# A change to a kernel

A Trainium2 kernel in raw Bass. Each change is traced through the code before it is run; then its result is given, and at the end why.

## The inputs

From the reference program:

~~~python
D_MODEL = 2048
BATCH = 1
SEQ = 256
DEPTH = 1
BRANCH_WIDTH = 1024
N_BRANCH = 3
GLA_HEADS = 4
GLA_DK = 128
GLA_DV = 256
GLA_RANK = 16
GLA_TAU = 16.0
GLA_CHUNK = 64
SWA_Q_HEADS = 16
SWA_KV_HEADS = 2
SWA_HEAD_DIM = 64
SWA_WINDOW = 128
MOBA_HEADS = 8
MOBA_HEAD_DIM = 128
MOBA_BLOCK = 256
MOBA_TOPK = 3
MOBA_Q_CHUNK = 16
DEEPNORM_ALPHA = (2 * DEPTH) ** 0.25
DEEPNORM_BETA = (8 * DEPTH) ** -0.25
LN_EPS = 1e-5
RMS_EPS = 1e-6
IN_SPLITS = (
    GLA_HEADS * GLA_DK, GLA_HEADS * GLA_DK, GLA_HEADS * GLA_DV, GLA_RANK, BRANCH_WIDTH,
    SWA_Q_HEADS * SWA_HEAD_DIM, SWA_KV_HEADS * SWA_HEAD_DIM, SWA_KV_HEADS * SWA_HEAD_DIM, BRANCH_WIDTH,
    MOBA_HEADS * MOBA_HEAD_DIM, MOBA_HEADS * MOBA_HEAD_DIM, MOBA_HEADS * MOBA_HEAD_DIM, BRANCH_WIDTH,
    N_BRANCH * D_MODEL,
)
VALUE_SEGMENTS = (2, 7, 11)
D_IN = sum(IN_SPLITS)
_first_inputs = first_inputs
_narrow_inputs = first_inputs
MIX_WIDTH = D_MODEL
CONV_CH = MIX_WIDTH // 2
CONV_GROUPS = 8
CHUNK = 64
def setup_inputs(seed=0):
    out = dict(first_inputs(seed))
    for name, value in second_inputs(seed + 1).items():
        if name != "x":
            out[name + "_2"] = value
    for name, value in third_inputs(seed + 2).items():
        if name != "x":
            out[name + "_3"] = value
    return out
def setup_inputs(seed=0):
    import zlib
    import numpy as np
    out = dict(_drawn_inputs(seed))
    spreads = {}
    factors = {'swa_sinks': 3.647, 'b_i_3': 6.288}
    for name, (base, spread) in spreads.items():
        noise = np.random.default_rng([zlib.crc32(name.encode()), seed]).standard_normal(out[name].shape)
        drawn = base * np.exp(spread * noise) if base else spread * noise
        out[name] = __import__('jax').numpy.asarray(drawn.astype(out[name].dtype))
    for name, factor in factors.items():
        out[name] = (out[name] * factor).astype(out[name].dtype)
    return out
~~~

## The kernel

This version passes the check below. Parts that the changes do not touch are left out, as marked.

~~~python
import math
from contextlib import ExitStack, contextmanager
import concourse.bass as bass
from concourse import mybir
import numpy as np
F32 = mybir.dt.float32
F32R = mybir.dt.float32r
I32 = mybir.dt.int32
ALU = mybir.AluOpType
ACT = mybir.ActivationFunctionType
AX = mybir.AxisListType.X
ds = bass.ds
P = 128
S = 256
D = 2048
KT = D // P
CH = 2
TW = 512
RING = 4
AHEAD = RING - 1
# ... lines 21 to 62 left out
MERGE = KT // CH + BW // P // CH
# ... lines 64 to 69 left out
    def now(self, sem, k=0):
# ... lines 71 to 73 left out
    def next(self, sem, k=1):
# ... lines 75 to 86 left out
class Section:
    def __init__(self, n, chunks, first, tiles, u0):
        self.n, self.chunks, self.first, self.tiles, self.u0 = n, chunks, first, tuple(tiles), u0
    def more(self, it):
        return it * (2 * self.chunks // RING)
    def chunk(self, u, c):
        return self.first + (u ^ self.u0) * self.chunks + c
    def taken(self, t):
        u = (t + self.u0) % 2
        return u, self.tiles[u] + t // 2 + 1
def plan_weights():
    first = [("aqk", 2), ("av", 2), ("bq", 2), ("bkv", 1), ("cqk", 4), ("cv", 2), ("ag", 2), ("bg", 2),
             ("cg", 2), ("merge", 12), ("wo", 4)]
    second = [("cval", 2), ("cgate", 2), ("qkv", 6), ("z", 2), ("ba", 1), ("wout2", 4),
              ("gu", 2 * D_FF2 // TW), ("down2", 4)]
    third = [("qkm", 3), ("qi", 1), ("vm", 2), ("qkc", 2), ("vc", 1), ("qka", 3), ("va", 2), ("om", 2),
             ("wout3", 4), ("up3", D_FF3 // TW), ("down3", 4)]
    order = first + second + third
    tiles, plan, widths, landed, u0 = [0, 0], {}, [], [], 0
    for name, n in order:
        chunks = {"down2": D_FF2 // P // CH, "down3": D_FF3 // P // CH}.get(name, KT // CH)
        plan[name] = Section(n, chunks, len(widths), tiles, u0)
        total = n * (chunks + BW // P // CH) if name == "merge" else n * chunks
        for c in range(total):
            widths.append(WIDTHS.get(name, TW))
            before = landed[-RING] if len(landed) >= RING else 0
            landed.append(before + 16)
        if name == "merge":
            tiles = [t + n for t in tiles]
        else:
            tiles[u0] += (n + 1) // 2
            tiles[1 - u0] += n // 2
            u0 = (u0 + n) % 2
    return plan, widths, landed
def tiles_of(eng, sec, unroll=False, opens=False):
# ... lines 122 to 135 left out
def build(nc, I, out):
    plan, widths, landed = plan_weights()
    ctx = ExitStack()
    with ctx:
        free = [-(-nc.sbuf_base // 32) * 32]
        def sb(name, shape, dt=F32, at=None):
            if at is None:
                at = free[0]
                free[0] += -(-4 * int(np.prod(shape[1:])) // 32) * 32
            return nc.alloc_sbuf_tensor_at(name, shape, dt, offset=at)
        def sem(name):
            return ctx.enter_context(nc.semaphore(name))
        ring = sb("ring", [P, RING, CH, TW])
        w_hi = sb("w_hi", [P, RING, CH, TW], F32R)
        w_lo = sb("w_lo", [P, RING, CH, TW], F32R)
# ... lines 151 to 156 stand in the diff
        xtok_r = sb("xtok_r", [P, 2, D], F32R, xtok_at)
        ln_at = free[0]
        ln_gb = sb("ln_gb", [P, 2, D])
        ln_r = sb("ln_r", [P, 2 * D], F32R, ln_at)
        ARENA = 20480
        arena_at = free[0]
        arena = sb("arena", [P, ARENA])
        arena_r = sb("arena_r", [P, ARENA], F32R, arena_at)
        def rounded(name, at, *shape):
            return sb(name, [P, *shape], F32R, arena_at + 4 * at)
        y1_hi, y1_lo = rounded("y1_hi", 10240, 24, S), rounded("y1_lo", 0, 24, S)
        m_hi, m_lo = rounded("m_hi", 16384, KT, S), rounded("m_lo", 6144, KT, S)
        y_hi, y_lo = rounded("y_hi", 4096, KT, S), rounded("y_lo", 0, KT, S)
        h_hi, h_lo = rounded("h_hi", 16384, RING, CH, S), rounded("h_lo", 18432, RING, CH, S)
        ident_r = sb("ident_r", [P, P], F32R)
        ident = ident_r[:].bitcast(F32)
        ones = sb("ones", [P, P])
        upper = sb("upper", [P, S])
        causal = sb("causal", [P, 384])
        band = sb("band", [P, 384])
        causalT = sb("causalT", [P, 384])
        ndist = sb("ndist", [P, 384])
        levels = sb("levels", [P, 7, P])
        colp = sb("colp", [P, 8, R_ALL])
        bmc = sb("bmc", [P, 3, KT])
        small = sb("small", [P, 512])
        alrT = arena[0:G_RANK, 19456:19456 + S]
        gwu = arena[0:G_RANK, 19712:19712 + 512]
        alr_w = arena[:, 4096:4096 + KT * G_RANK].rearrange("p (k c) -> p k c", c=G_RANK)
        alr_hi, alr_lo = rounded("alr_hi", 4352, KT, G_RANK), rounded("alr_lo", 4608, KT, G_RANK)
        ps = ctx.enter_context(nc.psum_tensor("ps", [P, 8, 512], F32))
# ... lines 188 to 208 left out
        w_landed = [sem(f"w_landed{s}") for s in range(RING)]
        hi_ready = [sem(f"hi_ready{s}") for s in range(RING)]
        lo_ready = [sem(f"lo_ready{s}") for s in range(RING)]
        w_used = [sem(f"w_used{s}") for s in range(RING)]
# ... lines 213 to 215 left out
        tile_done = [sem(f"tile_done{u}") for u in range(2)]
        tile_free = [sem(f"tile_free{u}") for u in range(2)]
# ... lines 218 to 242 left out
        silu_ready, y_gated, m_split = sem("silu_ready"), sem("y_gated"), sem("m_split")
        logits_ready, logits_used = sem("logits_ready"), sem("logits_used")
        max_ready, exp_done, probs_ready = sem("max_ready"), sem("exp_done"), sem("probs_ready")
        probsT_ready, probsT_out, o_ready, o_used = sem("probsT_ready"), sem("probsT_out"), sem("o_ready"), sem("o_used")
        sq_ready, ss_ready, root_ready = sem("sq_ready"), sem("ss_ready"), sem("root_ready")
# ... lines 248 to 253 stand in the diff
        y1 = area(0, 24, S)
        mergedT = area(6144, KT, S)
        sig = ln_gb[:, 0, 0:4 * S].rearrange("p (a s) -> p a s", a=4)
        mtmp = ln_gb[:, 0, 4 * S:8 * S].rearrange("p (a s) -> p a s", a=4)
        a_qk, a_v = area(6144, 8, S), area(8192, 2, BW)
# ... lines 259 to 268 left out
        y2 = area(0, KT, S)
# ... lines 270 to 277 left out
        l2_sq, l2_rn = xT[:, 0:KT, :], area(12288, 16, S)
# ... lines 279 to 288 left out
        hid = area(0, D_FF3 // P, S)
        f_sg = area(16384, 2, 4, S)
# ... lines 291 to 298 left out
        y3 = area(0, KT, S)
# ... lines 300 to 305 left out
        kif_w = area(11264, KT, W_KIF)
        kif_hi, kif_lo = rounded("kif_hi", 14976, KT, W_KIF), rounded("kif_lo", 18944, KT, W_KIF)
# ... lines 308 to 370 left out
        def _(sp):
# ... lines 372 to 374 left out
            def load(g, more, pieces):
                if g >= RING:
                    sp.wait_ge(lo_ready[g % RING], g // RING + more)
                at = 0
                for src in pieces:
                    sp.dma_start(ring[:, g % RING, :, at:at + src.shape[1]], src.rearrange(row, p=P))\
                      .then_inc(w_landed[g % RING], 16)
                    at += src.shape[1]
            def rows(c):
                return slice(c * CH * P, (c + 1) * CH * P)
            def tile_loads(name, w, col, width=TW, second=None, after=None, order=None):
                sec = plan[name]
                for t, u, it in tiles_of(sp, sec):
                    at = held(col + t * width if second is None else col + (u ^ sec.u0) * second + it * width)
                    for c in range(sec.chunks):
                        load(sec.chunk(u, c), sec.more(it), [w[rows(c if order is None else order[c]), ds(at, width)]])
                        if after is not None and t == 0:
                            after(c)
            def parameters(c):
                if c == RING:
                    sp.wait_ge(table_zeroed, 1)
                if c < RING:
                    return
                for dst, src in params[5 * (c - RING):5 * (c - RING) + 5]:
                    sp.dma_start(dst, src).then_inc(par_landed, 16)
            def piece_loads(name, w, pieces):
                sec = plan[name]
                for c in range(sec.chunks):
                    load(sec.first + c, 0, [w[rows(c), col:col + width] for col, width in pieces])
# ... lines 404 to 414 left out
            with sp.Fori(0, 4) as j:
                for b in range(3):
                    gate_at = held(C_MG + b * D + j * TW)
                    branch_at = held(j * TW)
                    for c in range(MERGE):
                        g, more = sec.first + b * MERGE + c, j * (3 * MERGE // RING)
                        if c < sec.chunks:
                            load(g, more, [w[rows(c), ds(gate_at, TW)]])
                        elif c > sec.chunks:
                            load(g, more, [I["w_branch"][rows(b * (BW // P // CH) + c - sec.chunks), ds(branch_at, TW)]])
# ... lines 425 to 432 left out
            tile_loads("gu", I["w_gate_up_2"], 0, second=D_FF2)
            tile_loads("down2", I["w_down_2"], 0)
            w = I["w_in_3"]
            for col, width, at in ((C_KI, 72, 0), (C_IF, 12, 72)):
                sp.dma_start(kif_w[:, :, at:at + width], w[:, col:col + width].rearrange("(k p) c -> p k c", p=P))\
# ... lines 438 to 447 left out
            tile_loads("up3", I["w_up_3"], 0)
            tile_loads("down3", I["w_down_3"], 0)
            for c in range(4):
                sp.wait_ge(x_cols, 4 * 4 + c + 1)
                sp.dma_start(out.rearrange("(t p) c -> p t c", p=P)[:, :, c * TW:(c + 1) * TW],
                             xtok[:, :, c * TW:(c + 1) * TW]).then_inc(out_written, 16)
# ... lines 454 to 467 left out
        def _(pe):
            n = Count()
            def products(out, left, right, start, stop):
                first = pe.matmul(out, left[0], right[0], start=start, stop=False)
                pe.matmul(out, left[0], right[1], start=False, stop=False)
                return first, pe.matmul(out, left[1], right[0], start=False, stop=stop)
            def chunk(g, more):
                pe.wait_ge(lo_ready[g % RING], g // RING + 1 + more)
            def tile(kind, u, g, more, chunks, src, width, opens=None, side=None):
                for c in range(chunks):
                    s = (g + c) % RING
                    if opens is not None:
                        normed, base = opens
                        if c in (2, 4):
                            transpose_x(range(c + 2, c + 4), normed)
# ... lines 483 to 488 stand in the diff
                            if kind == "F":
                                out, go = ps[:, 2 * u + e // 2, (e % 2) * S:(e % 2) * S + S], go and e % 2 == 0
                                end = end and (e % 2 == 1 or e == width // P - 1)
                                wv = [v[:, s, k, e * P:(e + 1) * P] for v in (w_hi, w_lo)]
                                first, last = products(out, wv, [v[:, k, :] for v in x], go, end)
                            else:
                                out = ps[:, 2 * u + e, 0:width]
                                wv = [v[:, s, k, 0:width] for v in (w_hi, w_lo)]
                                first, last = products(out, [v[:, k, e * P:(e + 1) * P] for v in x], wv, go, end)
                            if k == 0 and e == 0 and g + c > 0:
                                first.then_inc(w_used[(g + c - 1) % RING], 1)
                    if c == chunks - 1:
                        last.then_inc(tile_done[u], 1)
                    if side is not None:
                        next(side)
            def stationary(hi, lo, at=0):
                return lambda c, s: [v[:, at + c * CH:at + (c + 1) * CH, :] for v in (hi, lo)]
            def project(name, kind, src=stationary(x_hi, x_lo), width=TW, side=None):
                sec = plan[name]
# ... lines 508 to 520 stand in the diff
                def src(c, s):
                    pe.wait_ge(y_part, parts(c))
                    return stationary(y_hi, y_lo)(c, s)
                return src
            def project_pieces(name, ops, side=None):
                sec = plan[name]
# ... lines 527 to 529 left out
                pe.wait_ge(tile_free[u], sec.tiles[u])
                for c in range(sec.chunks):
                    g = sec.first + c
                    chunk(g, 0)
                    for k in range(CH):
                        x = [v[:, c * CH + k, :] for v in (x_hi, x_lo)]
                        banks = set()
                        for kind, col, m, bank, at in ops:
                            w = [v[:, g % RING, k, col:col + m] for v in (w_hi, w_lo)]
                            for e in range(1 if kind == "F" else 2):
                                go = c == 0 and k == 0 and bank not in banks
                                end = c == sec.chunks - 1 and k == CH - 1 and (kind, col, e) == closes[bank]
                                if kind == "F":
                                    first, last = products(ps[0:m, bank, at:at + S], w, x, go, end)
                                else:
                                    first, last = products(ps[:, bank, at + e * m:at + e * m + m],
                                                           [v[:, e * P:(e + 1) * P] for v in x], w, go, end)
                                if not banks and k == 0 and g > 0:
                                    first.then_inc(w_used[(g - 1) % RING], 1)
                                banks.add(bank)
                    if c == sec.chunks - 1:
                        last.then_inc(tile_done[u], 1)
# ... lines 552 to 559 left out
            def transpose_x(groups, normed):
                for g in groups:
                    if g % 2 == 0 and normed:
# ... lines 563 to 624 left out
            def inputs_of(A):
                if A.kind == "swa":
                    pe.wait_ge(root_ready, n.next(root_ready, 2))
                    pe.wait_ge(tile_free[plan["bkv"].u0], plan["bkv"].taken(0)[1])
# ... lines 629 to 642 left out
            def taken(name):
                for t in range(plan[name].n):
                    u, count = plan[name].taken(t)
                    pe.wait_ge(tile_free[u], count)
# ... lines 647 to 788 left out
            def square_sums(src, heads, tiles):
                pe.wait_ge(sq_ready, n.next(sq_ready))
                for g in range(heads // 2):
                    if g >= 4:
                        pe.wait_ge(root_ready, n.next(root_ready))
                    for e in range(tiles):
                        v = src[:, 2 * g * tiles:(2 * g + 2) * tiles, :].rearrange("p (h e) s -> p h e s", e=tiles)
                        last = pe.matmul(ps[:, 4 + g % 4, :].rearrange("p (h s) -> p h s", h=2), ones[:], v[:, :, e, :],
                                         start=(e == 0), stop=(e == tiles - 1))
# ... lines 798 to 801 left out
            project_opening("aqk", False)
# ... lines 803 to 809 left out
            for k in range(KT):
                for i, (w, x) in enumerate(((alr_hi, x_hi), (alr_hi, x_lo), (alr_lo, x_hi))):
                    last = pe.matmul(ps[0:G_RANK, 6, 0:S], w[:, k, :], x[:, k, :], start=(k == 0 and i == 0),
                                     stop=(k == KT - 1 and i == 2))
# ... lines 814 to 816 left out
            project("bq", "F", side=side)
            project_pieces("bkv", [("F", 0, P, 0, 0), ("F", P, P, 0, S)], side)
            project("cqk", "F", side=side)
            project("cv", "T", side=side)
            project("ag", "F", side=side)
            project("bg", "F", side=side)
            project("cg", "F", side=side)
            sec = plan["merge"]
            with pe.Fori(0, 4) as j:
                for b in range(3):
                    it, g, more = 3 * j + b, sec.first + b * MERGE, j * (3 * MERGE // RING)
                    gate, branch = sec.u0, 1 - sec.u0
                    pe.wait_ge(tile_free[gate], sec.tiles[gate] + it)
                    tile("F", gate, g, more, sec.chunks, stationary(x_hi, x_lo), TW)
                    pe.wait_ge(tile_free[branch], sec.tiles[branch] + it)
                    pe.wait_ge(y_split, 2 * b + 2)
                    tile("F", branch, g + sec.chunks, more, MERGE - sec.chunks, stationary(y1_hi, y1_lo, 8 * b), TW)
            def merged(c, s):
                pe.wait_ge(m_split, c // 2 + 1)
                return stationary(m_hi, m_lo)(c, s)
            project("wo", "T", merged)
            project_opening("cval")
            project("cgate", "F")
            project("qkv", "F")
            project("z", "F")
# ... lines 842 to 846 left out
            project_pieces("ba", [("F", 0, 16, 0, 0)])
# ... lines 848 to 908 left out
            pe.wait_ge(fac_ready, n.next(fac_ready))
            for h in range(GD_H):
                o = ps[:, 4 + h // 2, (h % 2) * S:(h % 2 + 1) * S]
                pe.matmul(o, d_vn[:, 0, h * P:(h + 1) * P], d_at[:, h, 0:S], start=True, stop=False)
                last = pe.matmul(o[:, P:S], d_vn[:, 1, h * P:(h + 1) * P], d_at[:, h, S:384], start=False, stop=True)
# ... lines 914 to 920 stand in the diff
            project_opening("qkm", side=side)
            project("qi", "F", side=side)
            project("vm", "T", width=384, side=side)
            project("qkc", "F", side=side)
            project("vc", "T", side=side)
            project("qka", "F", side=side)
            project("va", "T", width=384, side=side)
            project("om", "F", width=384, side=side)
            def mixed(c, s):
                pe.wait_ge(y_part, n.now(y_part) + (2, 3, 5, 5, 5, 5, 6, 6)[c])
# ... lines 931 to 937 stand in the diff
        def _(act):
            n = Count()
            def link(ins):
                ins.then_inc(act_order, 1)
                act.wait_ge(act_order, n.next(act_order))
            for c in range(4):
                act.dma_start(xtok[:, :, c * TW:(c + 1) * TW], I["x"].rearrange("(t p) c -> p t c", p=P)[:, :, c * TW:(c + 1) * TW])\
                   .then_inc(x_landed[c], 16)
            def split(g, more=0, rows=None):
                s, width = g % RING, TW
                if isinstance(more, int):
                    g, more = g + more * RING, 0
                    if g >= len(widths):
                        return
                    width = widths[g]
                act.wait_ge(w_landed[s], landed[g] + more * 16)
                if g >= RING:
                    act.wait_ge(w_used[s], g // RING + more)
                last = act.activation(w_hi[:, s, :, 0:width], ring[:, s, :, 0:width], ACT.Copy)
                if rows is not None:
                    last = act.activation(h_hi[:, s], hid[:, rows:rows + CH, :], ACT.Copy)
                last.then_inc(hi_ready[s], 1)
            def splits(sec, u, it, hidden=False, before=None, side=None, every=1):
                for c in range(AHEAD, AHEAD + sec.chunks):
                    if before is not None:
                        before(c - AHEAD)
                    split(sec.chunk(u, c), sec.more(it), c % sec.chunks * CH if hidden else None)
# ... lines 965 to 979 left out
            def prime_hidden(name):
                for c in range(AHEAD):
                    s = (plan[name].first + c) % RING
                    act.activation(h_hi[:, s], hid[:, c * CH:(c + 1) * CH, :], ACT.Copy).then_inc(h_primed_hi, 1)
            def take_x(groups):
                for g in groups:
                    act.wait_ge(xTp_ready, n.next(xTp_ready))
                    act.activation(x_hi[:, 2 * g:2 * g + 2, :].rearrange("p a s -> p (a s)"), ps[:, 4 + g % 4, :], ACT.Copy)\
# ... lines 988 to 991 left out
            def gates(name, dst, func, width=TW):
                sec = plan[name]
                per = width // P
                for t, u, it in tiles_of(act, sec):
                    splits(sec, u, it)
                    act.wait_ge(tile_done[u], sec.tiles[u] + it + 1)
                    act.activation(dst[:, ds(t * per, per), :].rearrange("p a s -> p (a s)"),
                                   ps[:, 2 * u:2 * u + 2, :].rearrange("p a s -> p (a s)")[:, 0:per * S],
                                   func).then_inc(tile_free[u], 1)
            def exp_steps(seq):
# ... lines 1002 to 1006 left out
                for s in range(4 * len(seq) + (8 if late else 6)):
# ... lines 1008 to 1025 left out
                    if s % 4 == 0 and 0 <= g < len(seq):
# ... lines 1027 to 1029 left out
                        for u in range(A.outs):
                            act.wait_ge(probsT_ready, at[probsT_ready] + outs(g) + u + 1)
                            act.activation(A.pT[:, u], ps[:, 6 + u, 0:384], ACT.Copy).then_inc(probsT_out, 1)
# ... lines 1033 to 1083 left out
            def silu_conv(t):
                act.wait_ge(conv3_done, t + 1)
                v = m3_qk[:, 4 * t:4 * t + 4]
                act.activation(v, v, ACT.Silu).then_inc(silu3_done, 1)
# ... lines 1088 to 1091 left out
            def hi_part3(ready, a, b):
                if ready is not None:
                    act.wait_ge(y3_ready, ready)
                act.activation(y_hi[:, a:b], y3[:, a:b], ACT.Copy).then_inc(y3_hi, 1)
# ... lines 1096 to 1125 left out
            def hi_part(p):
# ... lines 1127 to 1129 left out
                act.activation(y1_hi[:, 4 * p:4 * p + 4, :], y1[:, 4 * p:4 * p + 4, :], ACT.Copy).then_inc(y_hi_ready, 1)
# ... lines 1131 to 1143 left out
            def at_start(t):
                taken = opening(None)
                def before(c):
                    if t == 0:
                        taken(c)
                    elif c == 6:
                        act.wait_ge(par_landed, 16 * len(params))
                        act.activation(alr_hi[:], alr_w, ACT.Copy).then_inc(alr_hi_ready, 1)
# ... lines 1152 to 1159 left out
            for name in ("ag", "bg", "cg"):
                for t, u, it in tiles_of(act, plan[name], True):
                    splits(plan[name], u, it, side=side)
                    act.wait_ge(tile_done[u], plan[name].taken(t)[1])
                    if q >= 2:
                        act.wait_ge(y_gated, q - 1)
                    act.activation(gated[:, q % 2].rearrange("p a s -> p (a s)"),
                                   ps[:, 2 * u:2 * u + 2, :].rearrange("p a s -> p (a s)"), ACT.Silu).then_inc(tile_free[u], 1)
# ... lines 1168 to 1171 left out
            with act.Fori(0, 4) as j:
                for b in range(3):
                    g, more = sec.first + b * MERGE + AHEAD, j * (3 * MERGE // RING)
                    for c in range(sec.chunks):
                        if c + AHEAD == sec.chunks - 1:
                            new = g - AHEAD + sec.chunks
                            act.wait_ge(lo_ready[new % RING], new // RING + more)
                            act.dma_start(ring[:, new % RING],
                                          I["w_branch"][b * BW:b * BW + CH * P, ds(j * TW, TW)].rearrange(row, p=P))\
                               .then_inc(w_landed[new % RING], 16)
                        split(g + c, more)
                    act.wait_ge(tile_done[gate], sec.tiles[gate] + 3 * j + b + 1)
                    act.wait_ge(tile_free[branch], sec.tiles[branch] + 3 * j + b)
                    for cb in range(4):
                        last = act.activation(sig[:, cb], ps[:, 2 * gate + cb // 2, (cb % 2) * S:(cb % 2 + 1) * S], ACT.Sigmoid,
                                              bias=bmc[:, b, ds(4 * j + cb, 1)])
                        if cb == 3:
                            last.then_inc(tile_free[gate], 1)
                    for c in range(sec.chunks, MERGE):
                        split(g + c, more)
            act.wait_ge(stage_over, 1)
            load_ln(I["ln_g"], I["ln_b"])
# ... lines 1194 to 1208 stand in the diff
            sec = plan["qkv"]
            before = n.next(vec_ready, 2)
            for t, u, it in tiles_of(act, sec):
                splits(sec, u, it)
                act.wait_ge(tile_done[u], sec.tiles[u] + it + 1)
                act.wait_ge(vec_ready, before - 1 + t)
                act.activation(c_raw[:, u, :, RP:RP + S], ps[:, 2 * u:2 * u + 2, :].rearrange("p a (c s) -> p (a c) s", c=2),
                               ACT.Copy).then_inc(tile_free[u], 1)
            sec = plan["z"]
            for t, u, it in tiles_of(act, sec):
# ... lines 1219 to 1221 left out
                act.activation(v, v, ACT.Silu).then_inc(silu_done, 1)
                act.wait_ge(tile_done[u], sec.tiles[u] + 1)
                act.activation(c_z[:, 4 * t:4 * t + 4, :].rearrange("p a s -> p (a s)"),
                               ps[:, 2 * u:2 * u + 2, :].rearrange("p a s -> p (a s)"), ACT.Silu).then_inc(tile_free[u], 1)
# ... lines 1226 to 1236 left out
            for t in range(8):
                last = act.activation(y2[:, t], c_acc[:, t], ACT.Silu, bias=colp[:, t, R_CLB:R_CLB + 1],
# ... lines 1239 to 1246 left out
            with n.loop(act, 7, {xp_ready: 4}):
                for g in range(4):
                    act.wait_ge(xp_ready, n.next(xp_ready))
                    act.activation(d_xs[:, 4 * g:4 * g + 4].rearrange("p a b -> p (a b)"), ps[:, g, :],
                                   ACT.Copy).then_inc(xs_ready, 1)
# ... lines 1252 to 1258 left out
            hidden_gate("gu", lambda: load_ln(I["ln2_g_2"], I["ln2_b_2"]))
            act.wait_ge(tile_free[1], plan["gu"].tiles[1] + plan["gu"].n // 2)
# ... lines 1261 to 1264 left out
            def third_rows():
# ... lines 1266 to 1268 left out
                act.activation(kif_hi[:], kif_w, ACT.Copy).then_inc(kif_hi_ready, 1)
# ... lines 1270 to 1274 left out
            for t, u, it in tiles_of(act, sec, True):
                splits(sec, u, it, side=side)
                act.wait_ge(tile_done[u], sec.taken(t)[1])
                act.activation(e_gate[:, 3 * t:3 * t + 3, :].rearrange("p a s -> p (a s)"),
                               ps[:, 2 * u:2 * u + 2, :].rearrange("p a s -> p (a s)")[:, 0:3 * S],
                               ACT.Sigmoid).then_inc(tile_free[u], 1)
            hi_part3(3, 9, 12)
            load_ln(I["ln1_g_3"], I["ln1_b_3"])
            root_table()
            pass_by("wout3", unroll=True)
            ln_roots()
            sec = plan["up3"]
# ... lines 1287 to 1296 stand in the diff
            prime_hidden("down3")
            root_table()
            pass_by("down3", hidden=True, unroll=True)
            ln_roots()
        @block.vector
        def _(dve):
            n = Count()
            def link(ins):
                ins.then_inc(dve_order, 1)
                dve.wait_ge(dve_order, n.next(dve_order))
            def tt(o, a, b, op):
                return dve.tensor_tensor(o, a, b, op)
# ... lines 1309 to 1315 left out
            def constants():
# ... lines 1317 to 1342 left out
                link(tsc(ndist[:, P:S], ndist[:, P:S], -float(P), ALU.add))
# ... lines 1344 to 1357 left out
            def split(g, more=0, rows=None):
                s, width = g % RING, TW
                if isinstance(more, int):
                    g, more = g + more * RING, 0
                    if g >= len(widths):
                        return
                    width = widths[g]
                dve.wait_ge(hi_ready[s], g // RING + 1 + more)
                last = tt(w_lo[:, s, :, 0:width], ring[:, s, :, 0:width], w_hi[:, s, :, 0:width].bitcast(F32), ALU.subtract)
                if rows is not None:
                    last = tt(h_lo[:, s], hid[:, rows:rows + CH, :], h_hi[:, s].bitcast(F32), ALU.subtract)
                last.then_inc(lo_ready[s], 1)
            def splits(sec, u, it, hidden=False, before=None, side=None, every=1):
                for c in range(AHEAD, AHEAD + sec.chunks):
                    if before is not None:
                        before(c - AHEAD)
                    split(sec.chunk(u, c), sec.more(it), c % sec.chunks * CH if hidden else None)
# ... lines 1375 to 1391 left out
            def prime_hidden(name, times):
                for c in range(AHEAD):
                    s = (plan[name].first + c) % RING
                    dve.wait_ge(h_primed_hi, AHEAD * times + c + 1)
                    tt(h_lo[:, s], hid[:, c * CH:(c + 1) * CH, :], h_hi[:, s].bitcast(F32), ALU.subtract)\
                        .then_inc(h_primed, 1)
            def take_x(groups):
                for g in groups:
                    dve.wait_ge(xh_ready, n.next(xh_ready))
                    lo, hi = (v[:, 2 * g:2 * g + 2, :].rearrange("p a s -> p (a s)") for v in (x_lo, x_hi))
# ... lines 1402 to 1406 left out
            def take(name, dst, kind, width=TW, before=None, side=None):
                sec = plan[name]
                for t, u, it in tiles_of(dve, sec, before is not None or side is not None):
                    splits(sec, u, it, before=before and before(t), side=side)
                    dve.wait_ge(tile_done[u], sec.tiles[u] + it + 1)
                    if kind == "F":
                        per = width // P
                        dve.tensor_copy(dst[:, ds(t * per, per), :].rearrange("p a s -> p (a s)"),
                                        ps[:, 2 * u:2 * u + 2, :].rearrange("p a s -> p (a s)")[:, 0:per * S])\
                           .then_inc(tile_free[u], 1)
                    else:
                        dve.tensor_copy(dst[:, :, ds(t * width, width)], ps[:, 2 * u:2 * u + 2, 0:width])\
                           .then_inc(tile_free[u], 1)
            def take_narrow(name, m, bank, nar, dst):
                u, count = plan[name].taken(0)
                dve.wait_ge(tile_done[u], count)
                dve.tensor_copy(nar[0:m], ps[0:m, 2 * u + bank, 0:S]).then_inc(narrow_ready, 1)
                dve.wait_ge(narrowT_ready, n.next(narrowT_ready))
                dve.tensor_copy(dst, ps[:, 2 * u + bank, S:S + 2 * m]).then_inc(tile_free[u], 1)
                dve.wait_ge(tile_free[u], count)
            def wait_gates(name):
                for t in range(plan[name].n):
                    u, count = plan[name].taken(t)
                    dve.wait_ge(tile_free[u], count)
            def over():
                dve.sem_inc(stage_over, 1)
            def attention_steps(seq, scale, mask, y):
# ... lines 1434 to 1447 left out
                def lowered(g, u):
# ... lines 1449 to 1455 left out
                    else:
# ... lines 1457 to 1468 left out
                        stt(sm, ps[:, 4 + u, 0:384], scale(A), added, ALU.mult, ALU.add).then_inc(logits_used, 1)
# ... lines 1470 to 1479 left out
                def weights(g, u):
# ... lines 1481 to 1483 left out
                    if A.kind == "diff":
# ... lines 1485 to 1490 left out
                        stt(p0[:, P:384], p1[:, P:384], r[:, 3:4], p0[:, P:384], ALU.mult, ALU.add).then_inc(probs_ready, 1)
# ... lines 1492 to 1537 left out
            def layer_norm(name, hidden=False):
                sec = plan[name]
                for t, u, it in tiles_of(dve, sec, True):
                    splits(sec, u, it, hidden)
                    dve.wait_ge(tile_done[u], sec.tiles[u] + it + 1)
                    xv = xtok[:, :, t * TW:(t + 1) * TW]
                    stt(xv, xv, ALPHA, ps[:, 2 * u:2 * u + 2, :], ALU.mult, ALU.add).then_inc(tile_free[u], 1)
                    dve.wait_ge(tile_free[u], sec.tiles[u] + it + 1)
# ... lines 1546 to 1558 left out
            def third_mixers():
# ... lines 1560 to 1588 left out
                dve.tensor_reduce(lam[:, 0:2], lam_prod, AX, ALU.add).then_inc(lam_sum, 1)
# ... lines 1590 to 1682 left out
            def conv_step(t, k):
                sec = plan["qkm"]
                u, count = sec.taken(t)
                dve.wait_ge(tile_free[u], count)
# ... lines 1687 to 1701 left out
            def first_mixers():
# ... lines 1703 to 1783 left out
                u, count = plan["bkv"].taken(0)
                dve.wait_ge(kv_turned, 1)
                dve.tensor_copy(s_kd[:].rearrange("p a s -> p (a s)"), ps[:, 2 * u + 1, :])
                dve.tensor_copy(s_v[:].rearrange("p a s -> p (a s)"), ps[:, 2 * u, 0:S]).then_inc(tile_free[u], 1)
# ... lines 1788 to 1827 left out
            take("aqk", a_qk, "F", before=at_start)
# ... lines 1829 to 1836 left out
            u, count = plan["bkv"].taken(0)
            side = first_mixers()
            take("av", a_v, "T", side=side)
            take("bq", s_q, "F", side=side)
            pass_by("bkv", side=side, every=2)
            dve.wait_ge(tile_done[u], count)
# ... lines 1843 to 1847 left out
            take("cqk", m_qk, "F", side=side)
            take("cv", m_v, "T", side=side)
            q = 0
            for name in ("ag", "bg", "cg"):
                for t, u, it in tiles_of(dve, plan[name], True):
                    splits(plan[name], u, it, side=side)
                    dve.wait_ge(tile_free[u], plan[name].taken(t)[1])
# ... lines 1855 to 1862 left out
            with n.loop(dve, 4, {dve_order: 3, m_split: 1}) as j:
                for b in range(3):
                    for c in range(MERGE):
                        split(sec.first + b * MERGE + c + AHEAD, j * (3 * MERGE // RING))
                    dve.wait_ge(tile_done[branch], sec.tiles[branch] + 3 * j + b + 1)
                    dve.wait_ge(tile_free[gate], sec.tiles[gate] + 3 * j + b + 1)
# ... lines 1869 to 1871 left out
                    md = mergedT[:, ds(4 * j, 4), :].rearrange("p a s -> p (a s)")
                    tt(md if b == 0 else mt, sg, up, ALU.mult).then_inc(tile_free[branch], 1)
                    dve.wait_ge(tile_free[branch], sec.tiles[branch] + 3 * j + b + 1)
                    if b:
                        link(tt(md, md, mt, ALU.add))
                hi, lo = (v[:, ds(4 * j, 4), :].rearrange("p a s -> p (a s)") for v in (m_hi, m_lo))
                link(dve.tensor_copy(hi, md))
                tt(lo, md, hi.bitcast(F32), ALU.subtract).then_inc(m_split, 1)
# ... lines 1880 to 1894 stand in the diff
                dve.wait_ge(tile_done[u], sec.tiles[u] + it + 1)
                dve.tensor_copy(c_h[:, 4 * t:4 * t + 4, HP:HP + S],
                                ps[:, 2 * u:2 * u + 2, :].rearrange("p a (c s) -> p (a c) s", c=2))\
                   .then_inc(tile_free[u], 1)
            for k in range(SHORT_W):
                link(dve.tensor_copy(scw[:, k, :].rearrange("p (a t) -> p a t", a=3),
# ... lines 1901 to 1907 left out
            def wide_conv(t):
                before = n.now(wide_order, 2 * CONV_W)
                for k in range(CONV_W):
                    for e in range(2):
                        acc = c_acc[:, ds(t + e, 1), :].rearrange("p a s -> p (a s)")
                        win = c_h[:, ds(t + e, 1), k:k + S].rearrange("p a s -> p (a s)")
                        tap, bias = (colp[:, ds(t + e, 1), r:r + 1].rearrange("p a s -> p (a s)")
                                     for r in (R_DWW + k, R_DWB))
                        if k == 0:
                            last = tsc(acc, win, tap, ALU.mult, bias, ALU.add)
                        else:
                            dve.wait_ge(wide_order, before + 2 * (k - 1) + e + 1)
                            last = stt(acc, win, tap, acc, ALU.mult, ALU.add)
# ... lines 1921 to 1926 left out
            with n.loop(dve, sec.n // 2, {dve_order: 2 * 3, wide_order: 2 * CONV_W}) as i:
                wide = wide_conv(2 * i)
                for t, u in ((2 * i, sec.u0), (2 * i + 1, 1 - sec.u0)):
                    for c in range(AHEAD, AHEAD + sec.chunks):
                        split(sec.chunk(u, c), sec.more(i))
                        next(wide)
                    if u != sec.u0:
                        next(wide, None)
                    dve.wait_ge(tile_free[u], sec.tiles[u] + i + 1)
                    for k in range(SHORT_W):
                        for c in range(4):
                            o = c_qkv[:, ds(4 * t + c, 1), :].rearrange("p a s -> p (a s)")
                            r = c_raw[:, u, c, k:k + S]
                            wk = scw[:, k, ds(4 * t + c, 1)]
                            last = tsc(o, r, wk, ALU.mult) if k == 0 else stt(o, r, wk, o, ALU.mult, ALU.add)
# ... lines 1942 to 1945 left out
            wide = wide_conv(6)
            for t, u, it in tiles_of(dve, plan["z"]):
                for c in range(AHEAD, AHEAD + plan["z"].chunks):
                    split(plan["z"].chunk(u, c))
                    next(wide)
            next(wide, None)
# ... lines 1952 to 1957 left out
            link(tt(t_x, t_ba[:, :, 8:16], gdndt.unsqueeze(1).to_broadcast([P, 2, 8]), ALU.add))
            stt(t_e, t_x, -1.0, t_x, ALU.mult, ALU.min).then_inc(vec_ready, 1)
            dve.wait_ge(act_ready, n.next(act_ready))
            link(stt(t_x, t_x, 0.0, t_e, ALU.max, ALU.add))
# ... lines 1962 to 1982 left out
            for h in range(GD_H):
                b, dt, db = 2 + 3 * (h % 2), d_dt[:, h % 2], d_db[:, h % 2]
                dve.wait_ge(mm_ready, n.next(mm_ready))
                stt(dt[:, 0:S], ps[:, b, 0:S], t_gc[:, 0, h:h + 1], causalT[:, 0:S], ALU.subtract, ALU.add)
                stt(dt[:, S:384], ps[:, b, P:S], t_gc[:, 1, h:h + 1], causalT[:, S:384], ALU.subtract, ALU.add)\
# ... lines 1988 to 2001 left out
            with n.loop(dve, 7, {yp_ready: 4, inv_ready: 4}) as lv:
                for g in range(4):
                    mk = levels[:, ds(lv, 1), :].to_broadcast([P, 4, P])
# ... lines 2005 to 2034 left out
            hidden_up("gu")
# ... lines 2036 to 2040 left out
            for t, u, it in tiles_of(dve, sec, True):
                splits(sec, u, it, before=opening(t), side=side if t else None)
                dve.wait_ge(tile_done[u], sec.taken(t)[1])
                dve.tensor_copy(e_raw[:, u, :, RP:RP + S],
                                ps[:, 2 * u:2 * u + 2, :].rearrange("p a (c s) -> p (a c) s", c=2)).then_inc(tile_free[u], 1)
            take("qi", i_q, "F", side=side)
            take("vm", m3_v, "T", 384, side=side)
            take("qkc", c3_qk, "F", side=side)
            take("vc", c3_v, "T", side=side)
            take("qka", a3_qk, "F", side=side)
            take("va", a3_v, "T", 384, side=side)
            sec = plan["om"]
            for t, u, it in tiles_of(dve, sec, True):
                splits(sec, u, it, side=side)
                dve.wait_ge(tile_free[u], sec.taken(t)[1])
                v = y3[:, 6 + 3 * t:9 + 3 * t]
                tt(v, v, e_gate[:, 3 * t:3 * t + 3], ALU.mult).then_inc(y3_ready, 1)
            lo_part3(6, 9, 12)
# ... lines 2059 to 2064 stand in the diff
            normed_cols(3)
_INS = [
    "x", "w_in", "gla_w_up", "gla_b", "gla_norm_g", "swa_sinks", "b_merge", "w_branch", "w_o", "ln_g", "ln_b", "w_in_2",
    "conv_dw_w_2", "conv_dw_b_2", "conv_ln_g_2", "conv_ln_b_2", "gdn_conv_w_2", "gdn_A_log_2",
    "gdn_dt_bias_2", "gdn_norm_w_2", "w_out_2", "ln1_g_2", "ln1_b_2", "w_gate_up_2", "w_down_2", "ln2_g_2",
    "ln2_b_2", "w_in_3", "conv_m_3", "b_i_3", "b_f_3", "m_norm_g_3", "lam_q1_3", "lam_k1_3", "lam_q2_3", "lam_k2_3",
# ... lines 2071 to 2091 left out
~~~

## The check

Each version is built for the chip and then run in the instruction-level simulator with its race detector on. The run must end, and the outputs must be finite and agree with the reference within bounds. A version can fail by a data race, a semaphore race, a deadlock, NaN or inf, wrong values, a read of memory that it has not written, or a refusal by the build. The simulator fills memory that was never written with NaN and refuses most reads of bytes that still belong to an earlier tile. The race detector takes semaphore waits and drains, with what follows from them, as order. Queue order serves between TensorE's matmuls and transposes, except in the row-tile case below; on another engine it does not order a compute instruction's write after an earlier compute instruction's read, whatever the distance. It also counts as data races, when nothing orders them, two engines on one PSUM bank and 32-partition quadrant, reads included; two matmuls from different row tiles of one tiling mode into one bank and quadrant; and two Pool instructions in which different Q7 cores both read or both write the same 16 partitions, the cores being counted from each operand's start partition. A wait on an engine's compute instruction covers its earlier compute instructions. Most reads of SBUF or PSUM bytes last written under another tensor's name are refused, padding included.

## Change 1, to the kernel above

~~~diff
--- before.py
+++ after.py
@@ -151,6 +151,7 @@
         xT_at = free[0]
         x_hi = sb("x_hi", [P, KT, S], F32R)
         x_lo = sb("x_lo", [P, KT, S], F32R)
+        x_both = sb("x_both", [P, 2, KT, S], F32R, xT_at)
         xT = sb("xT", [P, 2 * KT, S], at=xT_at)
         xtok_at = free[0]
         xtok = sb("xtok", [P, 2, D])
@@ -248,6 +249,7 @@
         mm_ready, mm_used, vec_ready, act_ready = sem("mm_ready"), sem("mm_used"), sem("vec_ready"), sem("act_ready")
         fac_ready, fac_used = sem("fac_ready"), sem("fac_used")
         lam_landed, hid_ready = sem("lam_landed"), sem("hid_ready")
+        cross_out, gate_silu = sem("cross_out"), sem("gate_silu")
         conv_ready, silu_done, wide_order = sem("conv_ready"), sem("silu_done"), sem("wide_order")
         lm_ready, xp_ready, xs_ready, yp_ready, inv_ready = (sem(k) for k in (
             "lm_ready", "xp_ready", "xs_ready", "yp_ready", "inv_ready"))
@@ -483,6 +485,19 @@
                         pe.wait_ge(xTp_used, base + c + 1)
                     chunk(g + c, more)
                     x = src(c, s)
+                    if kind == "wide":
+                        for k in range(CH):
+                            for e in range(width // P):
+                                wv = [v[:, s, k, e * P:(e + 1) * P] for v in (w_hi, w_lo)]
+                                first = pe.matmul(ps[:, 4 * u + e, :].rearrange("p (h s) -> p h s", h=2), wv[0],
+                                                  x_both[:, :, c * CH + k, :], start=(c == 0 and k == 0), stop=False)
+                                last = pe.matmul(ps[:, 4 * u + e, 0:S], wv[1], x_hi[:, c * CH + k, :], start=False,
+                                                 stop=(c == chunks - 1 and k == CH - 1))
+                                if k == 0 and e == 0:
+                                    first.then_inc(w_used[(g + c - 1) % RING], 1)
+                        if c == chunks - 1:
+                            last.then_inc(tile_done[u], 1)
+                        continue
                     for k in range(CH):
                         for e in range(width // P if kind == "F" else 2):
                             go, end = c == 0 and k == 0, c == chunks - 1 and k == CH - 1
@@ -508,13 +523,13 @@
                 for t, u, it in tiles_of(pe, sec, side is not None):
                     pe.wait_ge(tile_free[u], sec.tiles[u] + it)
                     tile(kind, u, sec.chunk(u, 0), sec.more(it), sec.chunks, src, width, side=side)
-            def project_opening(name, normed=True, side=None):
+            def project_opening(name, normed=True, side=None, kind="F"):
                 sec, base = plan[name], n.now(xTp_used)
                 transpose_x(range(4), normed)
                 for t, u, it in tiles_of(pe, sec, side is not None, opens=True):
                     first = isinstance(t, int) and t == 0
                     pe.wait_ge(tile_free[u], sec.tiles[u] + it)
-                    tile("F", u, sec.chunk(u, 0), sec.more(it), sec.chunks, stationary(x_hi, x_lo), TW,
+                    tile(kind, u, sec.chunk(u, 0), sec.more(it), sec.chunks, stationary(x_hi, x_lo), TW,
                          (normed, base) if first else None, None if first else side)
             def in_parts(parts):
                 n.now(y_part, 5)
@@ -914,7 +929,7 @@
             last.then_inc(mm_ready, 1)
             square_sums(d_sq, GD_H, 1)
             project("wout2", "T", in_parts(lambda c: 1 if c < 4 else c - 2))
-            project_opening("gu")
+            project_opening("gu", kind="wide")
             pe.wait_ge(h_primed, AHEAD)
             project("down2", "T", hidden)
             side = third_mixers()
@@ -931,7 +946,7 @@
                 at = MIXED[c] * CH
                 return [v[:, at:at + CH, :] for v in (y_hi, y_lo)]
             project("wout3", "T", mixed)
-            project_opening("up3")
+            project_opening("up3", kind="wide")
             pe.wait_ge(h_primed, 2 * AHEAD)
             project("down3", "T", hidden)
         @block.scalar
@@ -1194,15 +1209,19 @@
             root_table()
             pass_by("wo", unroll=True)
             ln_roots()
+            def cross_half(u):
+                act.activation(f_sg[:, u], ps[:, 4 * u:4 * u + 4, S:2 * S], ACT.Copy).then_inc(cross_out, 1)
             def hidden_gate(name, then):
                 sec = plan[name]
                 for t, u, it in tiles_of(act, sec, opens=True):
                     splits(sec, u, it, before=opening(t, then))
+                    act.wait_ge(tile_done[u], sec.tiles[u] + it + 1)
                     if u == 0:
-                        act.wait_ge(tile_done[0], sec.tiles[0] + it + 1)
                         act.wait_ge(tile_free[1], sec.tiles[1] + it)
-                        act.activation(f_sg[:, 0].rearrange("p a s -> p (a s)"),
-                                       ps[:, 0:2, :].rearrange("p a s -> p (a s)"), ACT.Silu).then_inc(tile_free[0], 1)
+                    cross_half(u)
+                    if u == 0:
+                        act.wait_ge(tile_free[0], sec.tiles[0] + it + 1)
+                        act.activation(f_sg[:, 0], f_sg[:, 0], ACT.Silu).then_inc(gate_silu, 1)
             for t, u, it in tiles_of(act, plan["cval"], True):
                 splits(plan["cval"], u, it, before=opening(t))
             gates("cgate", c_acc, ACT.Sigmoid)
@@ -1287,10 +1306,10 @@
             for t, u, it in tiles_of(act, sec, opens=True):
                 splits(sec, u, it, before=opening(t, lambda: load_ln(I["ln2_g_3"], I["ln2_b_3"])))
                 act.wait_ge(tile_done[u], sec.tiles[u] + it + 1)
+                cross_half(u)
                 v = f_sg[:, u].rearrange("p a s -> p (a s)")
-                act.activation(v, ps[:, 2 * u:2 * u + 2, :].rearrange("p a s -> p (a s)"), ACT.Relu)\
-                   .then_inc(tile_free[u], 1)
                 act.wait_ge(tile_free[u], sec.tiles[u] + it + 1)
+                link(act.activation(v, v, ACT.Relu))
                 act.activation(hid[:, ds(4 * t, 4), :].rearrange("p a s -> p (a s)"), v, ACT.Square)\
                    .then_inc(hid_ready, 1)
             act.wait_ge(hid_ready, sec.n)
@@ -1880,15 +1899,20 @@
                 n.now(m_split, 1)
             over()
             layer_norm("wo")
+            def whole(u, count):
+                dve.wait_ge(cross_out, count)
+                return tt(f_sg[:, u], ps[:, 4 * u:4 * u + 4, 0:S], f_sg[:, u], ALU.add)
             def hidden_up(name):
                 sec = plan[name]
                 for t, u, it in tiles_of(dve, sec, opens=True):
                     splits(sec, u, it, before=opening(t))
-                    if u == 1:
-                        dve.wait_ge(tile_done[1], sec.tiles[1] + it + 1)
-                        dve.wait_ge(tile_free[0], sec.tiles[0] + it + 1)
-                        tt(hid[:, ds(4 * it, 4), :].rearrange("p a s -> p (a s)"), f_sg[:, 0].rearrange("p a s -> p (a s)"),
-                           ps[:, 2:4, :].rearrange("p a s -> p (a s)"), ALU.mult).then_inc(tile_free[1], 1)
+                    halves = whole(u, 2 * it + u + 1)
+                    if u == 0:
+                        halves.then_inc(tile_free[0], 1)
+                    else:
+                        link(halves)
+                        dve.wait_ge(gate_silu, it + 1)
+                        tt(hid[:, ds(4 * it, 4), :], f_sg[:, 0], f_sg[:, 1], ALU.mult).then_inc(tile_free[1], 1)
             sec = plan["cval"]
             for t, u, it in tiles_of(dve, sec, True):
                 splits(sec, u, it, before=opening(t))
@@ -2059,6 +2083,7 @@
             layer_norm("wout3")
             for t, u, it in tiles_of(dve, plan["up3"], opens=True):
                 splits(plan["up3"], u, it, before=opening(t))
+                whole(u, plan["gu"].n + t + 1).then_inc(tile_free[u], 1)
             prime_hidden("down3", 1)
             layer_norm("down3", hidden=True)
             normed_cols(2)
~~~

### Trace

1. Hunks in order.
 - `x_both` is a new F32R name [P,2,KT,S] at `xT_at`, over `x_hi` and `x_lo`.
 - New semaphores are `cross_out` and `gate_silu`.
 - `tile` gains kind "wide", which writes banks 4u..4u+3 and increments `w_used` and `tile_done`.
 - `project_opening` gains `kind`; "gu" and "up3" pass "wide".
 - ACT gains `cross_half`; `hidden_gate` and the up3 loop copy cols S:2S to `f_sg[:, u]`. Relu now runs in SBUF under `link`.
 - DVE gains `whole`. `hidden_up` uses it with `link` and `gate_silu`, and the up3 loop uses it to increment `tile_free[u]`.

2. `x_both` geometry. `x_hi` is the first allocation at `xT_at`, at 16*256*4 = 16384 bytes (a multiple of 32), and `x_lo` follows. So index 0 is `x_hi` and index 1 is `x_lo`, with no space added. The moving operand `x_both[:, :, k, :]` is [P,2,256], 512 columns, one bank. F32R agrees with the weights.

3. Who writes those bytes under that name? `take_x` writes `x_hi` on ACT, and DVE makes `x_lo`. Nothing printed writes `x_both`. The check refuses most reads of bytes last written under another name, so this is a real exposure. The passing code holds a pair of the same kind: `xtok_r` has exactly the shape and address of `xtok`, whose contents stay live as the residual from the first DMA to the output DMA. Any use of `xtok_r` would probably cross names too, but its uses are left out. The point stays open.

4. Arithmetic. Matmul 1 puts w_hi·x_hi in cols 0:S and w_hi·x_lo in S:2S. Matmul 2 adds w_lo·x_hi into 0:S. The sum of the halves equals the three old products. `start` is set at c=0, k=0 only, once per bank for each e. It clears that bank, and no other group is open there. The second matmul accumulates on bits just set. Values agree.

5. Tile parity and banks. The one-tile sections before gu are bkv and ba, so gu has u0 = 0. From qkm to om the odd sections are qkm 3, qi 1, vc 1, qka 3, so up3 also has u0 = 0. Tile 0 therefore writes banks 0-3 while the transposes use `ps[:, 4 + g % 4]`, banks 4-7. Does tile 1 meet unread transposes in 4-7? Tile 0 waits `xTp_used` at `base + c + 1` for c = 0..7, so all eight are consumed. Does tile 0 meet the last wout2 tile (u=1, banks 2,3)? The transposed columns are normalised ones, which need every wout2 tile read. That order runs through `xTp_used`.

6. Ring. The increment `w_used[(g + c - 1) % RING]` comes once per chunk, at k=0, e=0, and g is far above 0. `continue` skips only `side`, which is None for both callers.

7. gu trip 0. ACT waits `tile_done[0]`, copies banks 0-3 and raises `cross_out` to 1. DVE `whole(0, 1)` waits 1, reads cols 0:S and increments `tile_free[0]`. PE reuse of 0-3 waits for that, and the ACT read precedes it. ACT waits `tile_free[0]`, applies Silu and raises `gate_silu` to 1. For u=1, `cross_out` becomes 2, DVE adds and links, waits `gate_silu` 1, multiplies and increments `tile_free[1]`.
 On trip 1, ACT waits `tile_free[1] >= tiles[1] + 1` before overwriting `f_sg[:, 0]`. That same wait protects `f_sg[:, 1]`. There is no cross-engine gap, and the waits cannot form a cycle, because each refers to an earlier step.

8. up3 `cross_out` count: gu contributes `plan["gu"].n`, so `n + t + 1` is right. The ACT write of `f_sg[:, u]` at tile t follows the Square read at t-2. The wait on DVE's `tile_free` at t-1 rests on the ACT copy at t-1, which is later than that Square, so it is covered.

9. Now the new `link` calls. DVE's is `ins.then_inc(dve_order, 1)` then `dve.wait_ge(dve_order, n.next(dve_order))`. The wait value comes from a Python counter advanced once per traced call. Is the gu body traced once per tile, or is it a hardware loop? `tiles_of` is left out. However, `project_opening` asks `isinstance(t, int) and t == 0` of tiles from `opens=True`, and these bodies index with `ds(4 * it, 4)` and `ds(4 * t, 4)`. The unrolled `layer_norm` passes True and uses plain slices. So after the opening tiles, t and it are loop registers.

10. Do other loops with `link` compensate? Yes: `n.loop(dve, 4, {dve_order: 3, m_split: 1})` and `n.loop(dve, sec.n // 2, {dve_order: 2 * 3, ...})` declare the increments per trip. `tiles_of(dve, sec, opens=True)` never receives `n`, so it cannot. The old bodies here used only waits built from `it`, such as `tile_free[...] + it + 1`.

11. Run it. Let the first loop trip wait for K. `whole(1)` raises `dve_order` to K, and the wait holds correctly. On trip two the semaphore is already K, `whole(1)` will raise it to K+1, and the wait is still for K, so it passes at once. Next, `gate_silu` at `it + 1` was raised before `cross_half(1)` and says nothing about `whole(1)`. The multiply then reads `f_sg[:, 1]` while the DVE write is unordered. The Trainium skill says of VectorE that its DRAIN does not make a same-engine read after write safe.

12. ACT has the same shape in up3. `link(act.activation(v, v, ACT.Relu))` has a fixed wait from the second loop trip on, and Square reads `v` directly after it. The removed code ordered this pair through `tile_free[u]` at `it + 1`. After the loops both counters also lag their semaphores, so later DVE links such as those of the third mixers pass early.

13. Prime and down sections: `h_hi` at 16384 overlies `f_sg`. For gu, ACT waits `tile_free[1]` to the end, raised by the multiply. For up3 it waits `hid_ready`. down2 banks 0-3 wait for the `tile_free` counts. These close.

14. Weighing. Two faults stand. The `x_both` read would be met earlier, on gu's first chunk, if the name rule applies to this alias, which the live `xtok`/`xtok_r` pair makes doubtful. The uncounted `link` in a register loop leaves a same-engine write and read unordered on every schedule, in gu and again in up3. The forecast is a data race on `f_sg`, with a refused alias read as the runner-up.

Verdict before the run: it fails with a data race (chance of passing: 14 in 100).

### Result

The version read memory that it had not written, or went out of bounds.

~~~text
RuntimeError: Attempt to read data for sbuf tensor x_both_54 (id: 11) accessed memory that's potentially conflicting with
  - x_hi_52 (line 145, 
~~~

## Trying a fix

Step 3 raised it: the refused name `x_both_54` is the moving operand, the conflicting `x_hi_52` the writer; the message is cut there. One tensor must carry both halves. Steps 9 to 12 name a second fault, likely hidden behind it: its waits need counts that follow `it` and `t`.

~~~diff
--- before.py
+++ after.py
@@ -150,7 +150,6 @@
         w_lo = sb("w_lo", [P, RING, CH, TW], F32R)
         xT_at = free[0]
-        x_hi = sb("x_hi", [P, KT, S], F32R)
-        x_lo = sb("x_lo", [P, KT, S], F32R)
-        x_both = sb("x_both", [P, 2, KT, S], F32R, xT_at)
+        x_both = sb("x_both", [P, 2, KT, S], F32R)
+        x_hi, x_lo = x_both[:, 0], x_both[:, 1]
         xT = sb("xT", [P, 2 * KT, S], at=xT_at)
         xtok_at = free[0]
@@ -250,5 +249,5 @@
         fac_ready, fac_used = sem("fac_ready"), sem("fac_used")
         lam_landed, hid_ready = sem("lam_landed"), sem("hid_ready")
-        cross_out, gate_silu = sem("cross_out"), sem("gate_silu")
+        cross_out, gate_silu, up_whole = sem("cross_out"), sem("gate_silu"), sem("up_whole")
         conv_ready, silu_done, wide_order = sem("conv_ready"), sem("silu_done"), sem("wide_order")
         lm_ready, xp_ready, xs_ready, yp_ready, inv_ready = (sem(k) for k in (
@@ -1310,5 +1309,6 @@
                 v = f_sg[:, u].rearrange("p a s -> p (a s)")
                 act.wait_ge(tile_free[u], sec.tiles[u] + it + 1)
-                link(act.activation(v, v, ACT.Relu))
+                act.activation(v, v, ACT.Relu).then_inc(gate_silu, 1)
+                act.wait_ge(gate_silu, plan["gu"].n // 2 + t + 1)
                 act.activation(hid[:, ds(4 * t, 4), :].rearrange("p a s -> p (a s)"), v, ACT.Square)\
                    .then_inc(hid_ready, 1)
@@ -1911,5 +1911,6 @@
                         halves.then_inc(tile_free[0], 1)
                     else:
-                        link(halves)
+                        halves.then_inc(up_whole, 1)
+                        dve.wait_ge(up_whole, it + 1)
                         dve.wait_ge(gate_silu, it + 1)
                         tt(hid[:, ds(4 * it, 4), :], f_sg[:, 0], f_sg[:, 1], ALU.mult).then_inc(tile_free[1], 1)
~~~

The writes through `x_hi` and `x_lo` now carry the name that the wide matmul reads, at unchanged addresses and with no space added. `up_whole` reaches `it + 1` with each up tile; `gate_silu` stands at half of gu's tiles before up3 adds one per tile. Remaining risks are a left-out line that needs `x_hi` as a tensor handle, one more semaphore, and a bank or value fault further on. Passing is more likely than not. Chance of passing: 77 in 100.

The patched version passed the check.

The run confirms that the shared name and the two counted waits pass together; the patched version was not run on a chip. The shared name satisfies the check and leaves those addresses and that order as they were. If the opening tiles run in register loops, which rests on the left-out `tiles_of`, the two counted waits change the order itself: they follow the tile where `link` did not. No run tested them alone, so the second fault is argued, not shown. Nothing of the change is given up, and each wide matmul stays.

## Why change 1 failed

The deciding rule is the check's own: most reads of bytes last written under another tensor's name are refused, this matmul's among them. Before the change, `stationary(x_hi, x_lo)` read both halves under the names that wrote them.

The addresses do not change: index 0 and index 1 of the alias already held the right bytes. For this reported fault only the checker objects; a chip addresses bytes and would read the same values (not run).

The trace in hindsight. Step 3 had the cause: "Nothing printed writes `x_both`", beside the rule that refuses such a read. It then left the point open because `xtok_r` lies over `xtok`, and assumed that uses of `xtok_r` "would probably cross names too" with no such use printed. An alias may be written under its own name before it is read, as `y1_hi` is. Step 14 carried that doubt into the ranking. The printed take-up of the columns in `take_x`, the sole printed reader in `tile` and the check's text sufficed, and gu's first chunk precedes any later loop trip.

The second fault, in steps 9 to 12, is well argued: a Python-counted `link` in what look like register loops. The patched version replaces both links, with `up_whole` waited at `it + 1` and with `gate_silu` waited at `plan["gu"].n // 2 + t + 1`. No run shows the fault as a race, since the alias read stopped the first run and the one patch mended both. The parity, bank and `cross_out` counts in steps 5 to 8 recount correctly.

To carry over. When a change adds a second tensor name over live bytes, list, for each read through it, the name under which those bytes were last written. If that is another name, this check refuses most such reads even where the addresses and the order are right.
